# A change to a kernel

A Trainium2 kernel in raw Bass. Each change is traced through the code before it is run; then its result is given, and at the end why.

## The inputs

From the reference program:

~~~python
D_MODEL = 1024
BATCH = 1
SEQ = 256
DEPTH = 1
N_MIXERS = 2
ATT_HEADS = 8
ATT_HEAD_DIM = D_MODEL // ATT_HEADS
MOBA_BLOCK = 256
MOBA_TOPK = 3
MOBA_QUERY_CHUNK = 32
MLSTM_HEADS = 8
MLSTM_DV = D_MODEL // MLSTM_HEADS
MLSTM_DQK = MLSTM_DV // 2
MLSTM_CHUNK = 64
GATE_SOFTCAP = 15.0
D_FF = 4 * D_MODEL
RMS_EPS = 1e-6
N_ATTN_LAYERS = (DEPTH + N_MIXERS - 1) // N_MIXERS
N_MLSTM_LAYERS = DEPTH // N_MIXERS
DEPTH_2 = 2
CHUNK = 64
Q_BLOCK = 128
HEAD_DIM = 64
CONV_WIDTH = D_MODEL // 2
LRU_WIDTH = D_MODEL // 2
CONV_GROUPS = CONV_WIDTH // HEAD_DIM
LRU_HEADS = LRU_WIDTH // HEAD_DIM
SHORT_CONV_K = 3
LRU_CONV_K = 4
RG_C = 8.0
SB_HEADS = D_MODEL // HEAD_DIM
D_FF_2 = ((8 * D_MODEL // 3 + 255) // 256) * 256
N_MOD = 6
EPS = 1e-6
_drawn_inputs = setup_inputs
def setup_inputs(seed=0):
    out = dict(first_inputs(seed))
    for name, value in second_inputs(seed + 1).items():
        if name != "x":
            out[name + "_2"] = value
    return out
def setup_inputs(seed=0):
    import zlib
    import numpy as np
    out = dict(_drawn_inputs(seed))
    spreads = {}
    factors = {'l0_ada_b_2': 2.716,
     'l0_mix_norm_2': 8.0,
     'l0_conv_b_b_2': 64.0,
     'l0_rg_a_w_2': 3.487,
     'l0_rg_a_b_2': 64.0,
     'l0_rg_x_b_2': 64.0,
     'l0_ffn_norm_2': 64.0,
     'l1_ada_b_2': 4.141,
     'l1_mix_norm_2': 64.0,
     'l1_q_norm_2': 64.0,
     'l1_k_norm_2': 64.0,
     'l1_ffn_norm_2': 64.0,
     'l1_w_qkv_2': 2.669,
     'l1_w_out_2': 2.672}
    for name, (base, spread) in spreads.items():
        noise = np.random.default_rng([zlib.crc32(name.encode()), seed]).standard_normal(out[name].shape)
        drawn = base * np.exp(spread * noise) if base else spread * noise
        out[name] = __import__('jax').numpy.asarray(drawn.astype(out[name].dtype))
    for name, factor in factors.items():
        out[name] = (out[name] * factor).astype(out[name].dtype)
    return out
~~~

## The kernel

This version passes the check below. Parts that the changes do not touch are left out, as marked.

~~~python
from contextlib import ExitStack
import concourse.bass as bass
from concourse import mybir
F32 = mybir.dt.float32
F32R = mybir.dt.float32r
ALU = mybir.AluOpType
ACT = mybir.ActivationFunctionType
AX = mybir.AxisListType
P = 128
TOK = 256
NT = TOK // P
D = 1024
KB = D // P
CH = 512
# ... lines 15 to 18 left out
EPS = 1e-6
# ... lines 20 to 23 left out
SB_DH = D // SB_HEADS
# ... lines 25 to 30 left out
NJ_MLP = F_MLP // CH
NJ_SG = F_SG // 256
SC = P + TOK
U_QKV1 = 0
U_WO1 = U_QKV1 + 12
U_MLP = U_WO1 + 4
U_WIN = U_MLP + 4 * NJ_MLP
# ... lines 38 to 43 left out
R_CONV_A, R_CONV_B, R_CONV_BIAS, R_RG_A, R_RG_X, R_LAMBDA, N_ROWS = 0, 3, 7, 8, 9, 10, 11
def steps(text):
    return [(s[0], int(s[1:])) for s in text.split()]
# ... lines 47 to 59 stand in the diff
ADA_ORDER = tuple(range(12)), (0, 1, 2, 3, 4, 5, 8, 9, 6, 7, 10, 11)
QKV_CHUNKS = (0, 2, 1, 3, 4, 5)
# ... lines 62 to 66 left out
def block_program(nc, a, out):
    ctx = ExitStack()
    with ctx:
        def sb(name, shape, dt=F32):
            return ctx.enter_context(nc.sbuf_tensor(name, shape, dt))
        def ps(name, shape):
            return ctx.enter_context(nc.psum_tensor(name, shape, F32))
        def sem(name):
            return ctx.enter_context(nc.semaphore(name))
# ... lines 76 to 82 left out
        xn = sb("xn", [P, NT, D])
# ... lines 84 to 87 left out
        gain = sb("gain", [P, 4, D])
# ... lines 89 to 91 left out
        ones = sb("ones", [P, P])
        neg_dist = sb("neg_dist", [P, SC])
        sb_mask = sb("sb_mask", [P, P])
        cols = sb("cols", [P, LB, 16])
        silu_c = sb("silu_c", [P, KB])
        rg_w = sb("rg_w", [P, 2, LB, P])
        lam = sb("lam", [P, 10, LB])
# ... lines 99 to 104 stand in the diff
        qk_ss = sb("qk_ss", [P, 16])
        qk_rstd = sb("qk_rstd", [P, 16])
        att_max = sb("att_max", [P, 4, 2])
        att_nmax = sb("att_nmax", [P, 4, 2])
# ... lines 109 to 127 left out
        stick_keep, stick_left, stick_new = (gain[:, n, 0:2 * SC] for n in range(3))
# ... lines 129 to 145 left out
        acc = ps("acc", [P, 4, CH])
        ub = ps("ub", [P, 2, CH])
        tp = ps("tp", [P, 2, CH])
        o_bank = [acc[:, b, :] for b in range(4)] + [ub[:, 0, :], ub[:, 1, :], tp[:, 0, :], tp[:, 1, :]]
        def acc_tile(t):
            return acc[:, 2 * t:2 * t + 2, :].rearrange("p b n -> p (b n)")
# ... lines 152 to 160 left out
        def out_pairs(n):
            b = slice(2 * n, 2 * n + 2)
            if n < 2:
# ... lines 164 to 188 stand in the diff
        lo_done = sem("lo_done")
        w_used = sem("w_used")
        half_done = sem("half_done")
        tile0_done = sem("tile0_done")
# ... lines 193 to 198 left out
        ada_out = sem("ada_out")
        ada_gain_done = sem("ada_gain_done")
        consts = sem("consts")
        pool_chain = sem("pool_chain")
        dve_chain = sem("dve_chain")
        act_chain = sem("act_chain")
        cols_T = sem("cols_T")
        cols_done = sem("cols_done")
        lam_exp = sem("lam_exp")
        lam_done = sem("lam_done")
# ... lines 209 to 214 stand in the diff
        xn_done = sem("xn_done")
# ... lines 216 to 218 left out
        x_ready = sem("x_ready")
# ... lines 220 to 240 left out
        z_ready = sem("z_ready")
# ... lines 242 to 247 stand in the diff
        so_ready = sem("so_ready")
# ... lines 249 to 257 left out
        post_scaled = sem("post_scaled")
# ... lines 259 to 287 left out
        gains = [a["norm_mix_pre"][0], a["norm_mix_post"][0], a["norm_ffn_pre"][0], a["norm_ffn_post"][0],
                 a["l0_mix_norm_2"], a["l0_ffn_norm_2"], a["l1_mix_norm_2"], a["l1_ffn_norm_2"]]
        H0 = {"mlp": 0, 0: NJ_MLP, 1: NJ_MLP + NJ_SG}
        C0 = {"qkv1": 0, "win": 4, "qkv2": 5}
        T0 = {"qkv1": 0, "win": 1, "qkv2": 2}
        SG_U = (U_SG0, U_SG1)
        S0 = {0: 0, 1: NJ_SG - 1}
        def parts_to(u, i=None, per=0):
            return plus(2 * u, i, 2 * per)
# ... lines 297 to 300 left out
        def _(sp):
# ... lines 302 to 327 left out
            def load_ada(slot, rb, cols_of, before=None, i=None, per=0):
# ... lines 329 to 332 left out
                sp.dma_start(ada_slot[slot].unsqueeze(1), src).then_inc(ada_loaded[slot], 16)
            def load_mix(n):
                if n >= 6:
                    sp.wait_ge(mix_used, n - 5)
                sp.dma_start(mix_slot[n % 6], ada_w[0][:, n // 2, n % 2 * D:(n % 2 + 1) * D]).then_inc(mix_loaded[n % 6], 16)
            def load_gain(n):
                sp.dma_start(gain[:, n % 4, :], gains[n].partition_broadcast(P)).then_inc(gain_loaded[n], 16)
# ... lines 340 to 347 stand in the diff
            proj_T_half(U_QKV1 + 3, qkv1, QKV_CHUNKS[1] * CH + HALF)
# ... lines 349 to 355 left out
            for dst, src in vectors:
                sp.dma_start(dst, src).then_inc(rows_loaded, 16)
            small = []
# ... lines 359 to 365 stand in the diff
                    small.append((rg_w[q, g, :, q], a[name].rearrange("(b e) i j -> e i b j", e=2)[e]))
            for c in range(2, 6):
                for h in range(2):
                    u, col = U_QKV1 + 2 * c + h, QKV_CHUNKS[c] * CH
# ... lines 370 to 440 left out
            for c in range(6):
# ... lines 442 to 448 stand in the diff
            sp.wait_ge(stored, 16 * len(parts))
        @block.gpsimd
        def _(pool):
            n_chain = [0]
            def chained(ins):
                n_chain[0] += 1
                ins.then_inc(pool_chain, 1)
                pool.wait_ge(pool_chain, n_chain[0])
# ... lines 457 to 461 left out
            n_rstd = [0]
            def row_rstd(tiles=(0, 1)):
                for t in tiles:
                    n_rstd[0] += 1
                    pool.wait_ge(sq_done, n_rstd[0])
# ... lines 467 to 480 stand in the diff
            chained(pool.affine_select(out=ident[:, :], in_=ident[:, :], compare_op=ALU.not_equal, fill=1.0,
# ... lines 482 to 488 stand in the diff
                              allow_small_or_imprecise_dtypes=True))
            chained(pool.memset(sb_mask[:, :], 0.0))
            pool.affine_select(out=sb_mask[:, :], in_=sb_mask[:, :], compare_op=ALU.is_ge, fill=NEG, base=-1,
                               pattern=[[-1, P]], channel_multiplier=1).then_inc(consts, 1)
            for lo, n, q0 in ((0, P, 0), (P, TOK, P)):
                part = neg_dist[:, lo:lo + n]
                pool.affine_select(out=part, in_=part, compare_op=ALU.is_ge, fill=NEG, base=q0,
                                   pattern=[[-1, n]], channel_multiplier=1).then_inc(consts, 1)
# ... lines 497 to 510 stand in the diff
            start_sums(1, 2)
            row_rstd()
            pool.wait_ge(ada_gain_done, 3)
            chained(pool.memset(stick_new, 0.0))
            for last in (P - 1, SC - 1, SC + P - 1):
                pool.memset(stick_new[:, last:last + 1], 1.0).then_inc(new_sticks, 1)
            row_rstd()
        @block.scalar
        def _(act):
            n_chain = [0]
            def chained(ins):
                n_chain[0] += 1
                ins.then_inc(act_chain, 1)
                act.wait_ge(act_chain, n_chain[0])
            def split_hi(u, i=None, per=0):
                if u >= U_END:
                    return
                for v in range(2 * u, 2 * u + (1 if u == 0 else 2)):
                    split_part(v, i, per)
            def split_part(v, i=None, per=0):
                act.wait_ge(w_loaded[v % SLOTS], plus(16 * (v // SLOTS + 1), i, 16 * 2 * per // SLOTS))
                if v >= SLOTS:
                    act.wait_ge(w_used, plus(v - SLOTS + 1, i, 2 * per))
                act.activation(w_hi[:, v % SLOTS, :], w_raw[:, v % SLOTS, :], ACT.Copy).then_inc(hi_done, 1)
# ... lines 535 to 542 stand in the diff
            n_norm = [0]
            def norm(u, layer=None, parts=(0, 0, 0, 0)):
                k = n_norm[0]
# ... lines 546 to 553 stand in the diff
                        act.wait_ge(x_ready, 2 * (k - 1) + t + 1)
# ... lines 555 to 594 stand in the diff
                    if layer and c == 10:
                        act.wait_ge(x_ready, 8)
                    act.wait_ge(ada_sum, 12 * layer + n + 1)
                    dst = mod[:, c * CH:(c + 1) * CH] if c < 10 else gate_ffn[:, (c - 10) * CH:(c - 9) * CH]
                    act.activation(dst, sum_bank(12 * layer + n), ACT.Copy).then_inc(ada_out, 1)
# ... lines 600 to 604 left out
            def copy_features(u, bank, dst, b):
                act.wait_ge(w_used, parts_to(u + 2))
                act.activation(dst[:, b:b + 3:2, :], bank.rearrange("p (b n) -> p b n", n=TOK), ACT.Copy).then_inc(cT_a, 1)
            def copy_T(dst, ct, b, scale=1.0):
                act.wait_ge(cT0, ct + 1)
                act.activation(dst[:, b:b + 2, :], chunk_banks(ct)[:, 0, :].rearrange("p (b n) -> p b n", n=TOK),
                               ACT.Copy, scale=scale).then_inc(cT_a, 1)
# ... lines 612 to 617 stand in the diff
                    split_hi(U_QKV1 + n)
                elif step == "X":
                    act.wait_ge(cols_T, 1)
                    act.activation(cols[:, :, 0:N_ROWS], ub[:, 0, 0:64].rearrange("p (b r) -> p b r", r=16)[:, :, 0:N_ROWS],
                                   ACT.Copy).then_inc(cols_done, 1)
# ... lines 623 to 628 stand in the diff
                elif step == "E" and n < 4:
                    copy_features(U_QKV1 + 2 * n, acc[:, 2 * (n % 2), :], qkT, 4 * QKV_CHUNKS[n])
# ... lines 631 to 634 left out
                elif step == "A":
                    act.wait_ge(s_max, n + 1)
                    r = n % 4
                    for t, lo, w in ((0, 0, P), (1, P, TOK)):
                        act.activation(prob[:, r, lo:lo + w], prob[:, r, lo:lo + w], ACT.Exp, scale=DH ** -0.5,
                                       bias=att_nmax[:, r, t:t + 1], accum_out=att_sum[:, r, t:t + 1]).then_inc(s_exp, 1)
                elif step == "W":
                    act.wait_ge(pT_ready, n + 1)
                    act.activation(probT[:, n, :], tp[:, n % 2, 0:SC], ACT.Copy).then_inc(pT_copied, 1)
# ... lines 644 to 651 stand in the diff
                act.wait_ge(w_used, parts_to(u + 2))
                act.activation(gtok, tp[:, :, :], ACT.Relu).then_inc(act_h, 1)
                split_hi(u + 3)
# ... lines 655 to 683 left out
            def win_norm(u):
                n_norm[0] += 1
                act.wait_ge(half_done, 1)
# ... lines 687 to 707 stand in the diff
            win_norm(U_WIN)
            for step, n in LRU_STEPS:
# ... lines 710 to 734 left out
                elif step == "J":
                    act.wait_ge(lru_p, 1)
                    for b in range(LB):
                        last = act.activation(conv_a[:, b, :], uT[:, 4 + b, :], ACT.Copy,
                                              scale=cols[:, b, R_CONV_A + 2:R_CONV_A + 3])
# ... lines 740 to 813 left out
            for step, n in STICK_STEPS:
# ... lines 815 to 822 left out
                elif step == "N":
                    act.wait_ge(qk_ss_done, n + 1)
                    chained(act.activation(qk_rstd[:, :], qk_ss[:, :], ACT.Ln, scale=1.0 / SB_DH, bias=eps[:, 0:1]))
                    act.activation(qk_rstd[:, :], qk_rstd[:, :], ACT.Exp, scale=-0.5).then_inc(qk_rstd_done, 1)
                    if n == 3:
# ... lines 828 to 839 stand in the diff
                    if n >= 2:
                        act.wait_ge(wT_ready, n - 1)
                    act.activation(stick_w[:, n % 2, :].rearrange("p (h n) -> p h n", h=2), z, ACT.Sigmoid,
                                   scale=SB_DH ** -0.5).then_inc(z_beta, 1)
# ... lines 844 to 853 left out
        def _(dve):
            n_chain = [0]
            def chained(ins):
                n_chain[0] += 1
                ins.then_inc(dve_chain, 1)
                dve.wait_ge(dve_chain, n_chain[0])
            def split_lo(u, i=None, per=0):
                if u >= U_END:
                    return
                for v in range(2 * u, 2 * u + 2):
                    split_part(v, i, per)
            def split_part(v, i=None, per=0):
                if v == 1:
                    dve.wait_ge(hi0_done, 1)
                else:
                    dve.wait_ge(hi_done, hi_count(v, i, per))
                n = v % SLOTS
                dve.tensor_tensor(w_lo[:, n, :], w_raw[:, n, :], w_hi[:, n, :].bitcast(F32),
                                  ALU.subtract).then_inc(lo_done, 1)
# ... lines 873 to 877 left out
            n_norm, n_rstd = [0], [0]
            def norm_scale(t, g):
                chained(dve.tensor_tensor(xn[:, t, :], x[:, t, :], g, ALU.mult))
            def norm_rows(t, g, shift):
                n_rstd[0] += 1
                dve.wait_ge(rstd_done, n_rstd[0])
                src, op, by = (x[:, t, :], ALU.mult, g) if shift is None else (xn[:, t, :], ALU.add, shift)
                for g in range(2):
                    c = slice(g * CH, (g + 1) * CH)
                    dve.scalar_tensor_tensor(xn[:, t, c], src[:, c], rstd[:, t:t + 1], by[:, c], ALU.mult,
                                             op).then_inc(xn_done, 1)
            def norm_lo(t, q):
                k = n_norm[0]
                n_norm[0] += t * q
# ... lines 892 to 956 stand in the diff
                dve.wait_ge(norm_scaled, 2)
                norm_rows(1, g, shift)
                split_part(2 * u + 2)
# ... lines 960 to 967 left out
            def add_gated(t, n=None):
                part = columns(n)
                return dve.tensor_tensor(x[:, t, part], x[:, t, part], xn[:, t, part], ALU.add)
            def gated(t, g, n=None):
# ... lines 972 to 982 stand in the diff
                dve.wait_ge(x_ready, 2 * n + 1)
                norm_scale(0, g)
                dve.wait_ge(w_used, parts_to(u_end))
                gate(1, g_mod)
                norm_rows(0, g, shift)
                add_gated(1).then_inc(x_ready, 1)
# ... lines 989 to 1038 left out
            def ada_gain(layer, c, out):
                dve.wait_ge(ada_out, out)
                g = 4 + 2 * layer + (c == 4)
                dve.wait_ge(gain_loaded[g], 16)
                part = mod[:, c * D:(c + 1) * D]
                dve.scalar_tensor_tensor(part, part, 1.0, gain[:, g % 4, :], ALU.add, ALU.mult).then_inc(ada_gain_done, 1)
# ... lines 1045 to 1050 left out
            def copy_features(u, bank, dst, b):
                dve.wait_ge(w_used, parts_to(u + 2))
                dve.tensor_copy(dst[:, b + 1:b + 4:2, :], bank.rearrange("p (b n) -> p b n", n=TOK)).then_inc(cT_v, 1)
            def copy_T(dst, ct, b, scale=1.0):
                dve.wait_ge(cT1, ct + 1)
                dve.tensor_scalar(dst[:, b + 2:b + 4, :], chunk_banks(ct)[:, 1, :].rearrange("p (b n) -> p b n", n=TOK),
                                  scale, None, ALU.mult).then_inc(cT_v, 1)
# ... lines 1058 to 1071 stand in the diff
                dve.wait_ge(lam_exp, 1)
                e, s, s2, q, m = (lam[:, n, :] for n in (1, 3, 4, 5, 6))
                chained(dve.tensor_scalar(lam[:, 2, :], e, 2.0, None, ALU.add))
# ... lines 1075 to 1125 left out
                    dve.wait_ge(o_hi, n + 1)
                    bank_lo(aT_lo[:, n, :], aT_hi[:, n, :], o_bank[n][:, 0:TOK]).then_inc(o_lo, 1)
# ... lines 1128 to 1134 stand in the diff
                    ada(ada_of(j, t), j // 2 + 1, 1 + t, plus(j, i, 2), before, i, 6, 1)
                else:
# ... lines 1137 to 1183 left out
            with dve.Fori(0, (NJ_MLP - 4) // 2) as i:
                for q in range(2):
# ... lines 1186 to 1194 stand in the diff
                for b in range(LB):
                    ins = dve.tensor_scalar(dst[:, b, :], src[:, b, :], cols[:, b, row + width - 1:row + width],
                                            cols[:, b, bias:bias + 1], ALU.mult, ALU.add)
                chained(ins)
            def conv_taps(dst, src, row, width):
                for s in range(1, width):
                    if s > 1:
                        chained(ins)
                    for b in range(LB):
                        w = cols[:, b, row + width - 1 - s:row + width - s]
                        ins = dve.scalar_tensor_tensor(dst[:, b, s:], src[:, b, :TOK - s], w, dst[:, b, s:],
# ... lines 1206 to 1317 left out
            def qk_norm(c):
# ... lines 1319 to 1321 left out
                if c >= 2:
                    dve.wait_ge(cT1, T0["qkv2"] + c - 1)
                dve.tensor_tensor(dst, src, qk_rstd[:, :].unsqueeze(2).broadcast_to([P, 16, SB_DH]),
                                  ALU.mult).then_inc(chunk_v, 1)
            def stick_mask(p):
# ... lines 1327 to 1338 stand in the diff
            for step, n in STICK_STEPS:
                if step == "L":
                    split_part(2 * U_QKV2 + n)
# ... lines 1342 to 1344 left out
                elif step == "E":
# ... lines 1346 to 1356 stand in the diff
                    bank, hi, lo = out_pairs(n)
# ... lines 1358 to 1361 left out
            dve.wait_ge(ada_out, 24)
            gated_out(5, U_END, gate_ffn)
        @block.tensor
        def _(pe):
# ... lines 1366 to 1421 left out
            def down(u, h, i=None, per=0, first=False, lo_count=0, final=False, operand=(hT_hi, hT_lo)):
                if final:
# ... lines 1424 to 1426 left out
                        down_block(2 * u + k, 2 * h + k, t, n, False, False, lo=False, operand=operand)
# ... lines 1428 to 1440 stand in the diff
                    for n in range(2):
                        for k in range(2):
                            hi(1, n, k)
                            last = lo(1, n, k)
                            if n == 1:
                                last.then_inc(w_used, 1)
# ... lines 1447 to 1449 left out
                for k in range(2):
# ... lines 1451 to 1461 left out
                    else:
                        for t in range(NT):
                            for n in range(2):
                                last = down_block(v, 2 * h + k, t, n, first and k == 0, False, operand=operand)
                    last.then_inc(w_used, 1)
            n_norm = [0]
# ... lines 1468 to 1474 stand in the diff
                                            ident[:, :])
# ... lines 1476 to 1589 left out
            def out_unit(u, order, n, operand=None, lo_count=0, parts=(0, 1)):
                c, h = order[n]
                project(u + n, h, lambda t: acc[:, 2 * t + c, :], first=order[0][1], operand=operand, tile0=n == 3,
                        lo_count=lo_count, parts=parts)
            def chunk_T(ct, before):
# ... lines 1595 to 1598 left out
                for g, done in enumerate((cT0, cT1)):
                    for b in range(2):
                        for t in range(NT):
                            last = pe.transpose(chunk_banks(ct)[:, g, b * TOK + t * P:b * TOK + (t + 1) * P],
# ... lines 1603 to 1608 stand in the diff
                return pe.matmul(ub[:, h % 2, P:SC], q[:, P:TOK], k[:, :], start=True, stop=True)
# ... lines 1610 to 1666 left out
            tp_banks = tp[:, 0, :], tp[:, 1, :]
# ... lines 1668 to 1670 left out
            def ada_sums(layer, n0, n1):
                for n in range(n0, n1):
                    c, m = ADA_ORDER[layer][n], 12 * layer + n
                    if m >= 8:
                        pe.wait_ge(ada_out, m - 1)
                    of = mod_next if layer and c < 4 else mod
                    pe.matmul(sum_bank(m), ones[:, :], of[:, c * CH:(c + 1) * CH], start=True,
# ... lines 1678 to 1686 stand in the diff
                if j == 1:
# ... lines 1688 to 1703 left out
            pe.wait_ge(hT_lo_done, NJ_MLP)
# ... lines 1705 to 1711 stand in the diff
                if step == "U" and 1 < n < 10:
                    c = n // 2
                    if n == 2:
                        pe.wait_ge(ada_out, 8)
                    if c == 2:
                        pe.wait_ge(cT_a, C0["win"] + 1)
# ... lines 1718 to 1723 left out
                elif step == "U" and n >= 10:
# ... lines 1725 to 1729 left out
                    out_unit(U_WOUT0, OUT_HI_FIRST, n - 10, (hT_hi, hT_lo) if n < 12 else None,
                             lo_count=y if n % 2 == 0 else 0)
# ... lines 1732 to 1853 left out
~~~

## The check

Each version is built for the chip and then run in the instruction-level simulator with its race detector on. The run must end, and the outputs must be finite and agree with the reference within bounds. A version can fail by a data race, a semaphore race, a deadlock, NaN or inf, wrong values, a read of memory that it has not written, or a refusal by the build. The simulator fills memory that was never written with NaN and refuses most reads of bytes that still belong to an earlier tile. The race detector takes semaphore waits and drains, with what follows from them, as order. Queue order serves between TensorE's matmuls and transposes, except in the row-tile case below; on another engine it does not order a compute instruction's write after an earlier compute instruction's read, whatever the distance. It also counts as data races, when nothing orders them, two engines on one PSUM bank and 32-partition quadrant, reads included; two matmuls from different row tiles of one tiling mode into one bank and quadrant; and two Pool instructions in which different Q7 cores both read or both write the same 16 partitions, the cores being counted from each operand's start partition. A wait on an engine's compute instruction covers its earlier compute instructions. Most reads of SBUF or PSUM bytes last written under another tensor's name are refused, padding included.

## Change 1, to the kernel above

~~~diff
--- before.py
+++ after.py
@@ -47,13 +47,13 @@
 ATT_STEPS = steps("""L1 U0 H2 L2 U1 H3 E0 L3 U2 H4 T0 L4 U3 H5 L5 E1 X0 G0 G1 U4 H6 L6 Y0 U5 H7 E2 S0 L7 G2 G3 G4 U6 H8 A0 S1 L8
     U7 H9 E3 L9 W0 A1 S2 U8 H10 W1 G5 L10 A2 S3 G6 U9 H11 E4 W2 L11 A3 S4 G7 U10 H12 W3 G8 L12 A4 S5 G9 G10
     U11 E5 A5 W4 S6 V0 V1 V2 V3 S7 W5 H13 L13 A6 A7 G11 G12 U12 W6 W7 V4 V5 V6 V7 H14 L14 G13 U13 H15 L15 G14
-    U14 H16 L16 G15 U15""")
-STICK_STEPS = steps("""H4 L4 H5 L5 Q0 R0 N0 H6 L6 H7 L7 P4 H8 L8 P5 T0 H9 L9 P6 H10 L10 P7 Q1 R1 N1 H11 L11 P8 H12 L12
-    P9 T1 H13 L13 P10 H14 L14 P11 Q2 R2 N2 H15 L15 P12 H16 L16 P13 T2 H17 L17 P14 H18 L18 P15 Q3 R3 N3 H19 L19
-    P16 S0 H20 M0 L20 G0 A0 P17 T3 S1 H21 M1 L21 G1 A1 P18 S2 W0 H22 M2 L22 G2 A2 C0 P19 S3 W1 H23 M3 L23 G3 A3 E4 C1
-    P20 S4 W2 H24 M4 L24 G4 A4 C2 P21 S5 W3 V0 V1 H25 M5 L25 G5 A5 C3 O0 P22 S6 W4 V2 V3 H26 M6 L26 G6 A6 C4 O1
-    P23 S7 W5 E5 H27 M7 L27 G7 A7 C5 P24 W6 H28 L28 C6 P25 W7 V4 V5 C7 O2 H29 L29 P26 V6 V7 O3 H30 L30
-    P27 H31 L31 P28 H32 P29 H33 P30""")
+    G15 U14 H16 L16 U15""")
+STICK_STEPS = steps("""H4 L4 H5 L5 Q0 R0 N0 H6 L6 H7 L7 P4 H8 L8 P5 T0 B0 H9 L9 P6 H10 L10 P7 Q1 R1 N1 H11 L11 P8 H12 L12
+    P9 T1 B1 H13 L13 P10 H14 L14 P11 Q2 R2 N2 H15 L15 P12 H16 L16 P13 T2 B2 H17 L17 P14 H18 L18 P15 Q3 R3 N3 H19
+    P16 S0 M0 L19 G0 H20 A0 P17 T3 S1 M1 H21 D0 L20 G1 A1 P18 W0 S2 M2 D1 B3 H22 C0 G2 L21 A2
+    P19 W1 S3 M3 D2 H23 C1 G3 L22 A3 P20 W2 S4 M4 D3 H24 C2 E4 G4 L23 A4 P21 W3 S5 V0 V1 M5 D4 H25 C3 G5 L24 A5 O0
+    P22 W4 S6 V2 V3 M6 D5 H26 C4 G6 L25 A6 O1 P23 W5 S7 E5 M7 D6 H27 C5 G7 L26 A7 D7 P24 W6 H28 L27 C6
+    P25 W7 L28 V4 V5 C7 O2 H29 L29 P26 V6 V7 O3 H30 L30 P27 H31 L31 P28 H32 P29 H33 P30""")
 LRU_STEPS = steps("""B6 U0 H2 L2 U1 H3 E0 L3 M6 U2 H4 T0 L4 C0 B7 U3 H5 E1 L5 U4 H6 G0 L6 U5 H7 G1 D0 E2 M7
     L7 U6 H8 L8 D1 U7 H9 L9 Q0 E3 P0 U8 H10 Y0 L10 R0 J0 U9 H11 E4 L11 K0 W0 U10 H12 Z0 L12 Z1
     U11 H13 L13 I0 W1 U12 H14 U13""")
@@ -99,6 +99,7 @@
         sums = sb("sums", [P, 2])
         half_sums = sb("half_sums", [P, 4])
         var = sb("var", [P, 2])
+        log_var = sb("log_var", [P, 2])
         rstd = sb("rstd", [P, 2])
         half = sb("half", [P, 1])
         eps = sb("eps", [P, 1])
@@ -164,25 +165,28 @@
                 return acc[:, n, :].rearrange("p (b n) -> p b n", n=TOK), hT_hi[:, b, :], hT_lo[:, b, :]
             return ub[:, n - 2, :].rearrange("p (b n) -> p b n", n=TOK), aT_hi[:, b, :], aT_lo[:, b, :]
         def sum_bank(m):
-            if 4 <= m < 8:
-                return (acc[:, 1, :], ub[:, 0, :], ub[:, 1, :], acc[:, 2, :])[m - 4]
-            return (tp if m in (0, 1, 8, 9, 10, 11) else ub)[:, m % 2, :]
+            if m < 8:
+                return (tp[:, 1, :] if m < 4 else acc[:, 1, :], ub[:, 0, :], ub[:, 1, :], acc[:, 2, :])[m % 4]
+            return (tp if m < 12 else ub)[:, m % 2, :]
         def ada_of(j, t):
             return 3 * (j % 2) + t
         def blocks_in(banks):
             return banks.rearrange("p a (b n) -> p a b n", n=TOK)
         def blocks_of(banks):
             return banks.rearrange("p a (b n) -> p b a n", n=TOK)
-        NORMS_T = 1, 3, 5
+        NORMS_T = 3, 5
         def norm_banks(k, t):
             if k in NORMS_T:
                 return [acc[:, 2 * t, :], acc[:, 2 * t + 1, :]]
+            if k == 1:
+                return [acc[:, 0, :], acc[:, 1, :]]
             if k == 2:
                 return [tp[:, 0, :], tp[:, 1, :]]
             return [ub[:, 0, :], ub[:, 1, :]] if t else [tp[:, 0, :], tp[:, 1, :]]
         x_loaded = [sem("x_loaded0"), sem("x_loaded1")]
         rows_loaded = sem("rows_loaded")
         small_loaded = sem("small_loaded")
+        gain_spread = sem("gain_spread")
         gain_loaded = [sem(f"gain_loaded{n}") for n in range(8)]
         w_loaded = [sem(f"w_loaded{n}") for n in range(SLOTS)]
         hi_done = sem("hi_done")
@@ -209,6 +213,7 @@
         hi0_done = sem("hi0_done")
         sq_done = sem("sq_done")
         sq_half = sem("sq_half")
+        var_done = sem("var_done")
         x_half = sem("x_half")
         norm_scaled = sem("norm_scaled")
         rstd_done = sem("rstd_done")
@@ -242,6 +247,7 @@
         z_masked = sem("z_masked")
         z_keep = sem("z_keep")
         z_beta = sem("z_beta")
+        z_left = sem("z_left")
         z_w = sem("z_w")
         wT_ready = sem("wT_ready")
         wT_copied = sem("wT_copied")
@@ -340,8 +346,8 @@
             def load_x(t):
                 sp.dma_start(x[:, t, :], a["x"][0, t * P:(t + 1) * P, :]).then_inc(x_loaded[t], 16)
             load_x(0)
-            load_gain(0)
             proj_half(U_QKV1, qkv1, 0, 0)
+            sp.wait_ge(x_loaded[0], 16)
             load_x(1)
             proj_half(U_QKV1 + 1, qkv1, 0, 1)
             proj_T_half(U_QKV1 + 2, qkv1, QKV_CHUNKS[1] * CH)
@@ -359,7 +365,7 @@
             for g, name in enumerate(("l1_q_norm_2", "l1_k_norm_2")):
                 for e in range(2):
                     small.append((qk_gain[SB_DH * e:SB_DH * (e + 1), g:g + 1], a[name].rearrange("(p a) -> p a", a=1)))
-            sp.wait_ge(consts, 1)
+            sp.wait_ge(consts, 2)
             for g, name in enumerate(("l0_rg_a_w_2", "l0_rg_x_w_2")):
                 for e in range(2):
                     q = slice(LRU_HEAD * e, LRU_HEAD * (e + 1))
@@ -442,7 +448,7 @@
                 proj(U_QKV2 + 2 * c, qkv2, QKV_CHUNKS[c] * CH)
             project_out(U_WOUT1, w_out1, OUT_LO_FIRST)
             swiglu(1)
-            parts = ((0, slice(0, D)), (1, slice(0, CH)), (1, slice(CH, D)))
+            parts = [(t, slice(c * CH, (c + 1) * CH)) for t in range(NT) for c in range(2)]
             for n, (t, c) in enumerate(parts):
                 sp.wait_ge(x_ready, 11 + n)
                 sp.dma_start(out[0, t * P:(t + 1) * P, c], x[:, t, c]).then_inc(stored, 16)
@@ -467,14 +473,13 @@
                     chained(pool.tensor_scalar(var[:, t:t + 1], sums[:, t:t + 1], 1.0 / D, EPS, ALU.mult, ALU.add))
                     pool.tensor_tensor(rstd[:, t:t + 1], var[:, t:t + 1], half[:, 0:1], ALU.pow).then_inc(rstd_done, 1)
             n_half = [0]
-            def half_rstd(t, a, b):
+            def half_var(t, h):
                 n_half[0] += 1
+                n_rstd[0] += 1
                 pool.wait_ge(sq_half, n_half[0])
-                chained(pool.tensor_scalar(var[:, t:t + 1], half_sums[:, a:a + 1], EPS, None, ALU.add))
-                n_rstd[0] += 1
-                pool.wait_ge(sq_done, n_rstd[0])
-                chained(pool.tensor_tensor(var[:, t:t + 1], half_sums[:, b:b + 1], var[:, t:t + 1], ALU.add))
-                pool.tensor_tensor(rstd[:, t:t + 1], var[:, t:t + 1], half[:, 0:1], ALU.pow).then_inc(rstd_done, 1)
+                pool.tensor_scalar(var[:, t:t + 1], half_sums[:, 2 * t + h:2 * t + h + 1], EPS, None,
+                                   ALU.add).then_inc(var_done, 1)
+            pool.memset(ones[:, :], 1.0).then_inc(consts, 1)
             chained(pool.memset(half[:, :], -0.5))
             pool.memset(eps[:, :], EPS)
             chained(pool.memset(ident[:, :], 0.0))
@@ -482,7 +487,6 @@
                                        base=0, pattern=[[-1, P]], channel_multiplier=1))
             pool.memset(rg_w[:, :, :, :], 0.0).then_inc(consts, 1)
             row_rstd()
-            pool.memset(ones[:, :], 1.0).then_inc(consts, 1)
             chained(pool.iota(neg_dist[:, 0:P], pattern=[[1, P]], base=0, channel_multiplier=-1,
                               allow_small_or_imprecise_dtypes=True))
             chained(pool.iota(neg_dist[:, P:SC], pattern=[[1, TOK]], base=-P, channel_multiplier=-1,
@@ -497,14 +501,17 @@
             for step, n in ATT_STEPS:
                 if step == "E" and n < 3:
                     start_sums(0, n)
-            row_rstd((0, 0, 1, 1))
+            half_var(0, 0)
+            half_var(1, 0)
+            half_var(0, 0)
+            half_var(1, 0)
             pool.wait_ge(o_ready, HEADS)
             pool.wait_ge(mix_used, 16)
             start_sums(1, 0, mod_next)
-            half_rstd(0, 0, 1)
-            half_rstd(0, 0, 1)
-            half_rstd(1, 3, 2)
-            half_rstd(1, 2, 3)
+            half_var(0, 0)
+            half_var(0, 0)
+            half_var(1, 1)
+            half_var(1, 0)
             row_rstd()
             pool.wait_ge(xn_done, 16)
             start_sums(1, 1)
@@ -535,8 +542,18 @@
             def splits(u0, u1):
                 for u in range(u0, u1):
                     split_hi(u)
+            n_sq, n_var = [0], [0]
             def row_square(t, src):
+                n_sq[0] += 1
                 act.activation(squares[:, t, :], src, ACT.Square, accum_out=sums[:, t:t + 1]).then_inc(sq_done, 1)
+            def half_rstd(t, h):
+                n_sq[0] += 1
+                n_var[0] += 1
+                act.wait_ge(sq_done, n_sq[0])
+                act.wait_ge(var_done, n_var[0])
+                chained(act.activation(log_var[:, t:t + 1], half_sums[:, 2 * t + h:2 * t + h + 1], ACT.Ln,
+                                       bias=var[:, t:t + 1]))
+                act.activation(rstd[:, t:t + 1], log_var[:, t:t + 1], ACT.Exp, scale=-0.5).then_inc(rstd_done, 1)
             def half_square(t, h, src, done):
                 act.activation(squares[:, t, h * CH:(h + 1) * CH], src, ACT.Square, scale=D ** -0.5,
                                accum_out=half_sums[:, 2 * t + h:2 * t + h + 1]).then_inc(done, 1)
@@ -546,8 +563,6 @@
                 n_norm[0] += 1
                 ada_parts(layer, parts[0], parts[1])
                 for t in range(NT):
-                    if k == 1 and t == 0:
-                        continue
                     if k == 0:
                         act.wait_ge(x_loaded[t], 16)
                     else:
@@ -555,40 +570,25 @@
                     row_square(t, x[:, t, :])
                     if k == 4:
                         split_part(2 * u + 2 + t)
-                    if t == 0 or k in (2, 4):
+                    if t == 0 or k == 4:
                         ada_parts(layer, parts[1 + t], parts[2 + t])
+                    if t == 0 and k == 0:
+                        split_hi(u)
                     if t == 0 and k in (0, 4):
-                        norm_hi(k, 0, u if k == 0 else None)
-                if k in (2, 3, 5):
+                        norm_hi(k, 0)
+                if k in (3, 5):
                     norm_hi(k, 0)
-                if k in (0, 2):
+                if k == 0:
                     split_hi(u + 1)
                 elif k in (3, 5):
                     split_hi(u + 1)
                     ada_parts(layer, parts[2], parts[3])
                 norm_hi(k, 1)
-            def norm_hi(k, t, u=None):
+            def norm_hi(k, t):
                 for g in range(2):
-                    if u is not None and g == 1:
-                        split_hi(u)
                     act.wait_ge(nT_done, 4 * k + 2 * t + g + 1)
                     act.activation(aT_hi[:, 4 * g:4 * g + 4, t * P:(t + 1) * P],
                                    norm_banks(k, t)[g].rearrange("p (b n) -> p b n", n=P), ACT.Copy).then_inc(n_hi, 1)
-            def post_norm(n, u_end):
-                act.wait_ge(tile0_done, n + 1)
-                row_square(0, acc_tile(0))
-                if n == 0:
-                    split_part(2 * u_end + 2)
-                    act.wait_ge(x_ready, 1)
-                    row_square(0, x[:, 0, :])
-                act.wait_ge(w_used, parts_to(u_end))
-                if n == 0:
-                    act.wait_ge(post_scaled, 1)
-                row_square(1, acc_tile(1))
-                if n == 0:
-                    ada_parts(0, 0, 2)
-                    split_part(2 * u_end + 3)
-                    norm_hi(1, 0)
             def ada_parts(layer, n0, n1):
                 for n in range(n0, n1):
                     c = ADA_ORDER[layer][n]
@@ -612,6 +612,7 @@
             def copy_v(u, n):
                 act.wait_ge(w_used, parts_to(u + 2))
                 act.activation(vtok[:, 0, n * CH:(n + 1) * CH], acc[:, 2 * n, :], ACT.Copy).then_inc(v_a, 1)
+            act.dma_start(gain[0:1, 0, :], gains[0].rearrange("(a n) -> a n", a=1)).then_inc(gain_loaded[0], 16)
             norm(U_QKV1)
             for step, n in ATT_STEPS:
                 if step == "H":
@@ -623,6 +624,7 @@
                     act.activation(silu_c[:, :], ub[:, 0, 64:64 + KB], ACT.Silu).then_inc(cols_done, 1)
                     act.wait_ge(cols_done, 1)
                     chained(act.activation(lam[:, 0, :], cols[:, :, R_LAMBDA], ACT.Abs))
+                    act.preload_act_table_set("natural_log_exp_and_others")
                     act.activation(lam[:, 1, :], lam[:, 0, :], ACT.Exp, scale=-1.0).then_inc(lam_exp, 1)
                 elif step == "E" and n == 0:
                     copy_chunk(U_QKV1, acc[:, 0, :], T0["qkv1"])
@@ -644,8 +646,33 @@
                 elif step == "V":
                     act.wait_ge(o_ready, n + 1)
                     act.activation(aT_hi[:, n, :], o_bank[n][:, 0:TOK], ACT.Copy).then_inc(o_hi, 1)
-            post_norm(0, U_MLP)
-            norm(U_MLP)
+            def mlp_norm(u):
+                n_norm[0] += 1
+                act.wait_ge(w_used, parts_to(u - 1))
+                half_square(0, 0, acc[:, 0, :], sq_half)
+                half_square(1, 0, acc[:, 2, :], sq_half)
+                act.wait_ge(tile0_done, 1)
+                half_square(0, 1, acc[:, 1, :], sq_done)
+                half_rstd(0, 1)
+                split_part(2 * u + 2)
+                act.wait_ge(x_half, 1)
+                half_square(0, 0, x[:, 0, 0:CH], sq_half)
+                act.wait_ge(x_ready, 1)
+                half_square(0, 1, x[:, 0, CH:D], sq_done)
+                half_rstd(0, 1)
+                act.wait_ge(post_scaled, 2)
+                half_square(1, 1, acc[:, 3, :], sq_done)
+                half_rstd(1, 1)
+                norm_hi(1, 0)
+                split_part(2 * u + 3)
+                act.wait_ge(x_half, 2)
+                half_square(1, 0, x[:, 1, 0:CH], sq_half)
+                act.wait_ge(x_ready, 2)
+                half_square(1, 1, x[:, 1, CH:D], sq_done)
+                half_rstd(1, 1)
+                ada_parts(0, 0, 2)
+                norm_hi(1, 1)
+            mlp_norm(U_MLP)
             def mlp_first(u):
                 ada_parts(0, 2, 4)
                 split_hi(u + 2)
@@ -687,21 +714,25 @@
                 half_square(0, 0, acc[:, 0, :], sq_half)
                 act.wait_ge(tile0_done, 2)
                 half_square(0, 1, acc[:, 1, :], sq_done)
-                act.wait_ge(x_half, 1)
+                half_rstd(0, 1)
+                act.wait_ge(x_half, 3)
                 half_square(0, 0, x[:, 0, 0:CH], sq_half)
                 act.wait_ge(x_ready, 3)
                 half_square(0, 1, x[:, 0, CH:D], sq_done)
+                half_rstd(0, 1)
                 split_part(2 * u + 2)
                 act.wait_ge(w_used, parts_to(u))
                 half_square(1, 1, acc[:, 3, :], sq_half)
-                act.wait_ge(post_scaled, 3)
+                act.wait_ge(post_scaled, 4)
                 half_square(1, 0, acc[:, 2, :], sq_done)
+                half_rstd(1, 0)
                 norm_hi(2, 0)
                 split_part(2 * u + 3)
-                act.wait_ge(x_half, 2)
+                act.wait_ge(x_half, 4)
                 half_square(1, 0, x[:, 1, 0:CH], sq_half)
                 act.wait_ge(x_ready, 4)
                 half_square(1, 1, x[:, 1, CH:D], sq_done)
+                half_rstd(1, 1)
                 ada_parts(0, 4, 6)
                 norm_hi(2, 1)
                 ada_parts(0, 6, 8)
@@ -828,12 +859,12 @@
                         act.preload_act_table_set("sigmoid_and_others")
                 elif step == "E":
                     copy_v(U_QKV2 + 2 * n, n - 4)
-                elif step == "T":
+                elif step == "B":
                     copy_T(qkT, T0["qkv2"] + n, 4 * QKV_CHUNKS[n], qk_gain[:, n % 2:n % 2 + 1])
                 elif step == "G":
                     act.wait_ge(z_masked, n + 1)
                     if n >= 1:
-                        act.wait_ge(z_w, n)
+                        act.wait_ge(z_left, n)
                     z = ub[:, :, 0:SC]
                     act.activation(stick_keep.rearrange("p (h n) -> p h n", h=2), z, ACT.Sigmoid,
                                    scale=-SB_DH ** -0.5).then_inc(z_keep, 1)
@@ -892,65 +923,67 @@
                 dve.wait_ge(n_hi, 4 * k + 2 * t + q + 1)
                 part = (slice(None), slice(4 * q, 4 * q + 4), slice(t * P, (t + 1) * P))
                 bank_lo(aT_lo[part], aT_hi[part], norm_banks(k, t)[q].rearrange("p (b n) -> p b n", n=P)).then_inc(n_lo, 1)
-            def post_norm_scale(t, g):
+            half = slice(0, CH), slice(CH, D)
+            def scaled(t, h, g):
+                c = half[h]
+                return dve.tensor_tensor(xn[:, t, c], acc[:, 2 * t + h, :], g[:, c], ALU.mult)
+            def added(t, h):
+                c = half[h]
+                return dve.scalar_tensor_tensor(x[:, t, c], xn[:, t, c], rstd[:, t:t + 1], x[:, t, c], ALU.mult, ALU.add)
+            def gained(t, h, g):
+                c = half[h]
+                return dve.tensor_tensor(xn[:, t, c], x[:, t, c], g[:, c], ALU.mult)
+            def mlp_norm(u, g_post, g):
+                dve.wait_ge(sq_half, 1)
+                scaled(0, 0, g_post)
                 dve.wait_ge(sq_done, n_rstd[0] + 1)
-                chained(dve.tensor_tensor(xn[:, t, :], acc_tile(t), g, ALU.mult))
-            def post_norm_add(t, n):
-                dve.wait_ge(rstd_done, n)
-                dve.scalar_tensor_tensor(x[:, t, :], xn[:, t, :], rstd[:, t:t + 1], x[:, t, :], ALU.mult,
-                                         ALU.add).then_inc(x_ready, 1)
-            def post_norm_plain(u_end, g_post, g):
-                dve.wait_ge(tile0_done, 1)
-                post_norm_scale(0, g_post)
+                scaled(0, 1, g_post).then_inc(post_scaled, 1)
                 n_rstd[0] += 1
-                post_norm_add(0, n_rstd[0])
-                dve.wait_ge(w_used, parts_to(u_end))
-                dve.tensor_tensor(xn[:, 1, :], acc_tile(1), g_post, ALU.mult).then_inc(post_scaled, 1)
+                dve.wait_ge(rstd_done, n_rstd[0])
+                dve.wait_ge(post_scaled, 1)
+                added(0, 0).then_inc(x_half, 1)
+                added(0, 1).then_inc(x_ready, 1)
+                dve.wait_ge(sq_half, 2)
+                scaled(1, 0, g_post)
+                dve.wait_ge(w_used, parts_to(u))
+                scaled(1, 1, g_post).then_inc(post_scaled, 1)
                 dve.wait_ge(x_ready, 1)
                 norm_rows(0, g, None)
                 n_rstd[0] += 1
-                dve.wait_ge(post_scaled, 1)
-                post_norm_add(1, n_rstd[0])
-                split_part(2 * u_end + 2)
+                dve.wait_ge(rstd_done, n_rstd[0])
+                dve.wait_ge(post_scaled, 2)
+                added(1, 0).then_inc(x_half, 1)
+                added(1, 1).then_inc(x_ready, 1)
                 norm_lo(0, 0)
                 norm_lo(0, 1)
+                split_part(2 * u + 2)
                 dve.wait_ge(x_ready, 2)
                 norm_rows(1, g, None)
-                split_part(2 * u_end + 3)
+                split_part(2 * u + 3)
                 norm_lo(1, 0)
                 norm_lo(1, 1)
             def win_norm(u, g_post, g, shift):
-                half = slice(0, CH), slice(CH, D)
-                def scaled(t, h):
-                    c = half[h]
-                    return dve.tensor_tensor(xn[:, t, c], acc[:, 2 * t + h, :], g_post[:, c], ALU.mult)
-                def added(t, h):
-                    c = half[h]
-                    return dve.scalar_tensor_tensor(x[:, t, c], xn[:, t, c], rstd[:, t:t + 1], x[:, t, c], ALU.mult, ALU.add)
-                def gained(t, h):
-                    c = half[h]
-                    return dve.tensor_tensor(xn[:, t, c], x[:, t, c], g[:, c], ALU.mult)
                 def residual(t):
                     n_rstd[0] += 1
                     dve.wait_ge(rstd_done, n_rstd[0])
-                    dve.wait_ge(post_scaled, 2 + 2 * t)
+                    dve.wait_ge(post_scaled, 3 + 2 * t)
                     added(t, 0).then_inc(x_half, 1)
                     added(t, 1).then_inc(x_ready, 1)
-                    dve.wait_ge(x_half, 1 + t)
-                    gained(t, 0)
+                    dve.wait_ge(x_half, 3 + t)
+                    gained(t, 0, g)
                     dve.wait_ge(x_ready, 3 + t)
-                    gained(t, 1).then_inc(norm_scaled, 1)
-                dve.wait_ge(sq_half, 1)
-                scaled(0, 0)
+                    gained(t, 1, g).then_inc(norm_scaled, 1)
+                dve.wait_ge(sq_half, 5)
+                scaled(0, 0, g_post)
                 dve.wait_ge(sq_done, n_rstd[0] + 1)
-                scaled(0, 1).then_inc(post_scaled, 1)
+                scaled(0, 1, g_post).then_inc(post_scaled, 1)
                 residual(0)
                 dve.wait_ge(half_done, 2)
-                scaled(1, 0).then_inc(post_scaled, 1)
+                scaled(1, 0, g_post).then_inc(post_scaled, 1)
                 dve.wait_ge(norm_scaled, 1)
                 norm_rows(0, g, shift)
-                dve.wait_ge(sq_half, 3)
-                scaled(1, 1).then_inc(post_scaled, 1)
+                dve.wait_ge(sq_half, 7)
+                scaled(1, 1, g_post).then_inc(post_scaled, 1)
                 norm_lo(0, 0)
                 residual(1)
                 norm_lo(0, 1)
@@ -972,11 +1005,14 @@
                 gate(t, g, n)
                 return add_gated(t, n)
             def gated_out(n, u_end, g_mod):
+                dve.wait_ge(half_done, n)
+                gated(0, g_mod, 0).then_inc(x_ready, 1)
                 dve.wait_ge(tile0_done, n + 1)
-                gated(0, g_mod).then_inc(x_ready, 1)
+                gated(0, g_mod, 1).then_inc(x_ready, 1)
+                dve.wait_ge(half_done, n + 1)
+                gated(1, g_mod, 0).then_inc(x_ready, 1)
                 dve.wait_ge(w_used, parts_to(u_end))
-                for c in range(2):
-                    gated(1, g_mod, c).then_inc(x_ready, 1)
+                gated(1, g_mod, 1).then_inc(x_ready, 1)
             def gated_norm(n, u_end, g_mod, g, shift):
                 dve.wait_ge(tile0_done, n + 1)
                 gated(0, g_mod).then_inc(x_ready, 1)
@@ -1058,14 +1094,18 @@
             def copy_v(u, n):
                 dve.wait_ge(w_used, parts_to(u + 2))
                 dve.tensor_copy(vtok[:, 1, n * CH:(n + 1) * CH], acc[:, 2 * n + 1, :]).then_inc(v_v, 1)
-            dve.wait_ge(gain_loaded[0], 16)
             for t in range(NT):
-                dve.wait_ge(x_loaded[t], 16)
-                norm_rows(t, gain[:, 0, :], None)
+                n_rstd[0] += 1
+                dve.wait_ge(rstd_done, n_rstd[0])
+                for c in range(2):
+                    dve.wait_ge(gain_spread, c + 1)
+                    dve.scalar_tensor_tensor(xn[:, t, c * CH:(c + 1) * CH], x[:, t, c * CH:(c + 1) * CH], rstd[:, t:t + 1],
+                                             acc[:, 2 + c, :], ALU.mult, ALU.mult).then_inc(xn_done, 1)
                 if t == 0:
+                    split_part(0)
                     dve.wait_ge(w_loaded[1], 16)
                     dve.tensor_copy(w_hi[:, 1, :], w_raw[:, 1, :]).then_inc(hi0_done, 1)
-                    split_lo(U_QKV1)
+                    split_part(1)
                 norm_lo(t, 0)
                 norm_lo(t, 1)
             def lambda_columns():
@@ -1128,7 +1168,7 @@
             dve.wait_ge(gain_loaded[1], 16)
             dve.wait_ge(gain_loaded[2], 16)
             dve.wait_ge(mix_used, 16)
-            post_norm_plain(U_MLP, gain[:, 1, :], gain[:, 2, :])
+            mlp_norm(U_MLP, gain[:, 1, :], gain[:, 2, :])
             def ada_third(j, t, i=None):
                 before = 3 * j - 2 + t if j > 1 else max(2 * j + t - 1, 0)
                 if t < 2:
@@ -1186,9 +1226,10 @@
                     mlp_slice(U_MLP + 6 + 4 * q, 2 + q, i)
             for j in range(NJ_MLP - 2, NJ_MLP):
                 mlp_slice(U_MLP + 4 * j - 2, j)
-            split_lo(U_WIN)
+            split_part(2 * U_WIN)
+            ada_gain(0, 1, 4)
+            split_part(2 * U_WIN + 1)
             dve.wait_ge(gain_loaded[3], 16)
-            ada_gain(0, 1, 4)
             dve.wait_ge(ada_gain_done, 1)
             win_norm(U_WIN, gain[:, 3, :], G_M, SH_M)
             def conv_last(dst, src, row, width, bias):
@@ -1327,12 +1368,17 @@
                 dve.wait_ge(z_ready, p + 1)
                 diag = ub[:, :, :].rearrange("p a (b n) -> p (a b) n", n=TOK)[:, :, 0:P]
                 dve.tensor_tensor(diag, diag, sb_mask[:, :].unsqueeze(1).broadcast_to([P, 4, P]), ALU.add).then_inc(z_masked, 1)
+            def stick_left_of(p):
+                n = 2 * SC - 1
+                if p >= 1:
+                    dve.wait_ge(z_w, p)
+                dve.wait_ge(z_keep, p + 1)
+                dve.tensor_tensor_scan(stick_left[:, 0:n][:, ::-1], stick_keep[:, 1:n + 1][:, ::-1],
+                                       stick_new[:, 0:n][:, ::-1], 1.0, ALU.mult, ALU.max).then_inc(z_left, 1)
             def stick_weights(p):
                 n = 2 * SC - 1
                 w = stick_w[:, p % 2, :]
-                dve.wait_ge(z_keep, p + 1)
-                chained(dve.tensor_tensor_scan(stick_left[:, 0:n][:, ::-1], stick_keep[:, 1:n + 1][:, ::-1],
-                                               stick_new[:, 0:n][:, ::-1], 1.0, ALU.mult, ALU.max))
+                dve.wait_ge(z_left, p + 1)
                 dve.wait_ge(z_beta, p + 1)
                 dve.tensor_tensor(w[:, 0:n], w[:, 0:n], stick_left[:, 0:n], ALU.mult).then_inc(z_w, 1)
             dve.wait_ge(new_sticks, 3)
@@ -1346,11 +1392,13 @@
                     copy_v(U_QKV2 + 2 * n, n - 4)
                 elif step == "N":
                     qk_norm(n)
-                elif step == "T":
+                elif step == "B":
                     copy_T(qkT, T0["qkv2"] + n, 4 * QKV_CHUNKS[n], qk_gain[:, n % 2:n % 2 + 1])
                 elif step == "M":
                     stick_mask(n)
                 elif step == "A":
+                    stick_left_of(n)
+                elif step == "D":
                     stick_weights(n)
                 elif step == "O":
                     dve.wait_ge(so_hi, n + 1)
@@ -1428,13 +1476,13 @@
                     def lo(t, n, k):
                         return pe.matmul(acc[:, 2 * t + n, :], operand[1][:, 2 * h + k, t * P:(t + 1) * P],
                                          w_hi[:, (2 * u + k) % SLOTS, n * CH:(n + 1) * CH], start=False, stop=k == 1)
-                    for n, k in ((0, 0), (0, 1), (1, 0))[:3 if lo_count else 2]:
+                    for n, k in ((0, 0), (0, 1)):
                         hi(0, n, k)
                     if lo_count:
                         pe.wait_ge(hT_lo_done, lo_count)
                     lo(0, 0, 0)
                     lo(0, 0, 1).then_inc(half_done, 1)
-                    for k in range(1 if lo_count else 0, 2):
+                    for k in range(2):
                         hi(0, 1, k)
                     lo(0, 1, 0)
                     lo(0, 1, 1).then_inc(tile0_done, 1)
@@ -1468,7 +1516,7 @@
             def norm_T(k, t):
                 for g, bank in enumerate(norm_banks(k, t)):
                     pe.wait_ge(xn_done, 4 * k + 2 * t + g + 1)
-                    if k == 2 and t == 1:
+                    if k in (1, 2) and t == 1:
                         pe.wait_ge(n_lo, 4 * k + g + 1)
                     for b in range(4):
                         last = pe.transpose(bank[:, b * P:(b + 1) * P], xn[:, t, (4 * g + b) * P:(4 * g + b + 1) * P],
@@ -1603,6 +1651,11 @@
                                                 tokbuf[:, par, t, (2 * g + b) * P:(2 * g + b + 1) * P], ident[:, :])
                     last.then_inc(done, 1)
             pe.wait_ge(consts, 1)
+            pe.wait_ge(gain_loaded[0], 16)
+            for n in range(2):
+                pe.matmul(acc[:, 2 + n, :], ones[0:1, :], gain[0:1, 0, n * CH:(n + 1) * CH], start=True,
+                          stop=True).then_inc(gain_spread, 1)
+            pe.wait_ge(consts, 2)
             first_unit(U_QKV1, (acc[:, 0, :], acc[:, 1, :]))
             def scores(h, q, k):
                 pe.matmul(ub[:, h % 2, 0:P], q[:, 0:P], k[:, 0:P], start=True, stop=True)
@@ -1678,9 +1731,8 @@
                               stop=True).then_inc(ada_sum, 1)
             pe.wait_ge(consts, 2)
             pe.wait_ge(mix_used, 16)
-            ada_sums(0, 0, 4)
-            pe.wait_ge(ada_out, 2)
-            entry(U_MLP, tp_banks)
+            ada_sums(0, 0, 3)
+            entry(U_MLP, tp_banks, before_T1=lambda: ada_sums(0, 3, 4), tile1_out=1)
             pe.wait_ge(ada_out, 4)
             def mlp_slice(j, i=None):
                 u = U_MLP + 4 * j - 2
@@ -1705,7 +1757,7 @@
             down(U_WIN - 2, 0, operand=last_h)
             down(U_WIN - 1, 1, final=True, operand=last_h)
             pe.wait_ge(ada_used, 22)
-            pe.wait_ge(post_scaled, 2)
+            pe.wait_ge(post_scaled, 3)
             ada_sums(0, 4, 7)
             entry(U_WIN, (acc[:, 0, :], acc[:, 1, :]), before_T1=lambda: ada_sums(0, 7, 8), tile1_out=5)
             for step, n in LRU_STEPS:
~~~

### Trace

1. Inventory of the diff.
 - Schedules: ATT moves G15; STICK adds B and D and shifts L, M.
 - `log_var` [P,2] is new.
 - `sum_bank` m<4 becomes tp1, ub0, ub1, acc2. Norm 1 uses acc0/acc1 for both tiles.
 - New semaphores: `gain_spread`, `var_done`, `z_left`.
 - SP: gain 0 load removed, `x_loaded[0]` wait added, `consts` wait becomes 2, output in four parts.
 - Pool: `half_rstd` becomes `half_var`; the `ones` memset is first; eight half_var calls.
 - ACT: `half_rstd` by Ln and Exp, `mlp_norm`, `win_norm` edits, row DMA of gain 0, table preload, G waits `z_left`, T becomes B.
 - DVE: `mlp_norm`, `win_norm` thresholds, `gated_out`, start of norm 0, `stick_left_of` split from `stick_weights`.
 - PE: two gain-spreading matmuls, `down` final order, norm_T wait for k=1, ada sums order.

2. Start. Pool increments `consts` at `ones` (1), then at `rg_w` (2). SP's rg_w loads wait 2. PE waits 1, then `gain_loaded[0]` 16, and multiplies `ones[0:1, :]` by `gain[0:1, 0, ...]`: K=1, M=128, N=512, one bank each into acc2 and acc3. Only partition 0 of gain is read, and the ACT DMA writes exactly that row. PE then waits 2, which follows the ident instructions. DVE reads x in SBUF and acc2/acc3 in PSUM, one PSUM tensor input, legal. The removed `x_loaded` waits are replaced by `rstd_done`, reached through ACT's squares, which wait `x_loaded[t]`.

3. Does `split_part(0)` on DVE deadlock? It needs `hi_done` 1. ACT now calls `split_hi(u)` at t=0 before `norm_hi(0,0)`, and for u=0 it performs only v=0. No DVE result is required first. `hi0_done` comes from DVE's own copy before `split_part(1)`. This closes.

4. Pool and ACT variance protocol. `half_var(t,h)` waits for the next `sq_half`, writes `var[:, t]`, and increments `var_done`. The mlp calls are in order (0,0), (1,0), (0,0), (1,0). So var_done 1 is var0 of the post norm, 2 is var1 of the post norm, 3 is var0 of the pre norm, and 4 is var1 of the pre norm.

5. ACT's `mlp_norm` by hand. `half_square(0,0,acc0)` gives sq_half 1 and `half_square(1,0,acc2)` gives sq_half 2. `half_square(0,1,acc1)` gives sq_done 3. The first `half_rstd(0, 1)` has n_sq=3 (two row_squares earlier) and n_var=1; it waits var_done 1, which is the right var0 write. `chained` makes the Ln complete before the Exp.

6. Second ACT call: after `x_half` 1, `half_square(0,0,x...)` gives sq_half 3. After `x_ready` 1, `half_square(0,1,x...)` gives sq_done 4. `half_rstd(0, 1)` now has n_sq=4, n_var=2, and waits `var_done >= 2`. Is value 2 the needed write? By step 4 it is half_var(1,0), triggered by sq_half 2 long before. The required write of `var[:, 0:1]` is the third Pool instruction, which waits sq_half 3 and signals var_done 3.

7. Can anything else order Pool's third write before this Ln? ACT's waits in between are `x_half` 1 and `x_ready` 1, both DVE increments from `added(0, ...)`. Those wait `rstd_done` 3 from the first half_rstd and `post_scaled` 1. None follows the third half_var. The `sq_done` wait is ACT's own. The w_loaded/w_used waits inside `split_part` precede sq_half 3, so they cannot imply the Pool write either. ACT's Ln reads `bias=var[:, t:t + 1]` with t=0 while Pool writes `var[:, 0:1]`: an unordered read and write of the same bytes.

8. The reverse direction, Pool's write after the first Ln, is ordered: sq_half 3 is issued after the chained Ln. The third call, half_rstd(1,1), has n_var=3 and needs write 2, so it is over-covered. The fourth has n_var=4 and needs write 4, exact. Only the second call is short by one.

9. In `win_norm`, sq_half values 5, 6, 7, 8 serve (0,0), (0,0), (1,1), (1,0). ACT calls half_rstd after each, with n_var 5 to 8, and the column not in var is passed each time. These match, so the mismatch comes from the early tile-1 square in mlp_norm alone.

10. DVE `mlp_norm`. acc0 is read after sq_half 1, acc1 after sq_done 3, acc2 after sq_half 2. acc3 is read after w_used, and ACT waits `post_scaled` 2 before its own read. No pair shares a bank at once. Tile 1 transposes in acc0/acc1 wait `n_lo` 5 and 6, the DVE readers of tile 0. ada sum m=3 writes acc2 through `before_T1`; the body of `entry` is left out, but xn_done 5/6 of tile 0 already lies behind `scaled(1, ...)` on DVE.

11. Deadlock in mlp_norm? DVE's first rstd needs ACT's first half_rstd, which needs Pool's half_var 1 and no DVE work of this norm. The tile-1 rstd needs post_scaled 2, issued before DVE waits for it. Progress holds.

12. Stick schedule. D0 precedes A1, so A1's `z_w` 1 is met. G1 waits `z_left` 1 from A0. D0 waits `z_beta` 1, the second sigmoid of G0. G2's stick_w reuse waits wT_ready 1, from W0, which needs D0; W0 is before G2. A middle trip such as M4 D3 G4 A4 repeats this. L runs 4 to 31 without a gap.

13. Output. `gated_out` makes four x_ready increments, in order (0,0), (0,1), (1,0), (1,1). SP waits 11 to 14 for the same four parts. This matches.

14. Weighing. The certain fault is steps 6 and 7: ACT waits for var_done 2 where only 3 covers `var[:, 0:1]`. Timing may often give the right value, but no semaphore orders the accesses, and the detector judges order rather than luck. No deadlock or illegal operand appears in the printed lines. The forecast is a data race on `var` between Pool and ScalarE in the MLP norm.

Verdict before the run: it fails with a data race (chance of passing: 4 in 100).

### Result

The version failed with a data race.

~~~text
RaceCondition: Single-core race (core 0)
READ(var) without proper synchronization with prior op WRITE(var) which is Pool instruction #30, but this READ is only synchronized with Pool instructions through #29.
Prior Instruction I-910 :  PL TensorScalarPtr wait:S[sq_half]>=3 out=[dt.float32@var_set:[[2, 128], [1, 1]]] in=[dt.float32@half_sums_set:[[4, 128], [1, 1]], 0.000001] op0=AluOpType.add reverse0=False op1=AluOpType.bypass reverse1=False apply_transpose=False is_tensor_scalar_addr=False is_scalar_tensor_tensor=False is_tensor_tensor_scan=False negate_second_output=False  update:S[var_done]++1
Current Instruction I-1171 : ACT Activation wait:S[var_done]>=2 out=[dt.float32@log_var_set:[[2, 128], [1, 1]]] in=[dt.float32@half_sums_set+1:[[4, 128], [1, 1]], dt.float32@var_set:[[2, 128], [1, 1]], 1, 0] func=ActivationFunctionType.Ln  update:S[act_chain]++1
~~~

## Trying a fix

Steps 6 and 7 found it: I-1171 is the Ln of the second `half_rstd(0, 1)`, waiting `var_done` 2. I-910, Pool #30, waits `sq_half` 3 and raises `var_done` to 3. That call needs 3; the other seven counts already cover their writes, so one local wait suffices.

~~~diff
--- before.py
+++ after.py
@@ -660,4 +660,5 @@
                 act.wait_ge(x_ready, 1)
                 half_square(0, 1, x[:, 0, CH:D], sq_done)
+                act.wait_ge(var_done, 3)
                 half_rstd(0, 1)
                 act.wait_ge(post_scaled, 2)
~~~

The added wait orders Pool's third `half_var` before the Ln that reads `var[:, 0:1]`. It cannot block: that write needs only `sq_half` 3, which ScalarE has already posted, and Pool has no other wait there. `n_var` still ends at 4, so `win_norm` keeps 5 to 8. The remaining risk is a second fault hidden by the first, in the new bank order, the stick schedule or the left-out body of `entry`. Chance of passing: 84 in 100.

The patched version passed the check.

The pass confirms that waiting for `var_done` 3 orders the second Ln after its Pool write, and that no second fault lay behind it for the checker; the patched version was not run on a chip. This cures the fault and gives up no overlap, since the Ln needs that write. The wait for 2 inside that call is now redundant. The third call already waited for 3, so it gains no order. The printed code shows no other place to mend.

## Why change 1 failed

The deciding rule is in the code: a count covers only the increments up to it, so a consumer that numbers its own calls must take tiles in the producer's order or wait for a count high enough to include the write it reads, unless other waits or drains, with what follows from them, already order that write before the read. Before the change both steps of this rstd ran on Pool with chained instructions, so `var` crossed no engine. The Trainium skill's architecture page says engines run in parallel, ordered only through semaphores, and calls unsynced access a real hazard. A chip could therefore read the post-norm half variance, finite but wrong; not run.

The trace in hindsight. Steps 4 to 7 decided it, and step 7 ruled out the other waits. Recounted: `sq_done` 3 and 4, `sq_half` 3, `n_lo` 5 and 6, `win_norm` 5 to 8, and the unbroken L4 to L31 all hold. Step 10 on `before_T1` leaned on the left-out body of `entry`, and step 12 on left-out lines for who raises `wT_ready`. The patched version's pass settles those doubts for the checker only, as well as steps 11 and 13.

To carry over. When a calculation is split across two engines and one counter serves several tiles, write out the producer's order and the consumer's order side by side, and check that each wait's number is at least the increment of the write it reads, and that a higher number cannot block.
